# A change to a kernel

A Trainium2 kernel in raw Bass. Each change is traced through the code before it is run; then its result is given, and at the end why.

## The inputs

From the reference program:

~~~python
D_MODEL = 1024
BATCH = 1
SEQ = 128
DEPTH = 1
DEC_BATCH = 1
DEC_SEQ = 1024
PAST_LEN = 128
GRID_W = 64
D_MIX = D_MODEL
D_POOL = D_MIX // 2
POOL_WINDOWS = (2, 4, 8, 16)
POOL_GROUP = D_POOL // len(POOL_WINDOWS)
D_SSM = D_MIX - D_POOL
SSM_P = 16
SSM_G = D_SSM // SSM_P
SSM_N = 64
D_FF = 4 * D_MODEL
EPS = 1e-6
kernel_name = "hybrid_pool_s5_dit_prefix_step"
F32 = jnp.float32
_drawn_inputs = setup_inputs
def setup_inputs(seed: int = 0) -> dict:
    key = jax.random.key(seed)
    ks = iter(jax.random.split(key, 40))
    def nrm(shape, scale):
        return jax.random.normal(next(ks), shape, F32) * scale
    n_idx = jnp.arange(SSM_N, dtype=F32)
    return {
        "x_prompt": nrm((BATCH, SEQ, D_MODEL), 1.0),
        "x_sample": nrm((DEC_BATCH, DEC_SEQ, D_MODEL), 1.0),
        "state_ssm": nrm((DEC_BATCH, DEPTH, 2, SSM_G, SSM_N, 2), 0.3),
        "c": nrm((DEC_BATCH, D_MODEL), 1.0),
        "c_ctx": nrm((D_MODEL,), 1.0),
        "norm_mix": 1.0 + nrm((DEPTH, D_MODEL), 0.02),
        "norm_mlp": 1.0 + nrm((DEPTH, D_MODEL), 0.02),
        "w_ada": nrm((DEPTH, D_MODEL, 6 * D_MODEL), 0.5 * D_MODEL ** -0.5),
        "b_ada": nrm((DEPTH, 6 * D_MODEL), 0.02),
        "w_in": nrm((DEPTH, D_MODEL, D_MIX), D_MODEL ** -0.5),
        "w_out": nrm((DEPTH, D_MIX, D_MODEL), D_MIX ** -0.5),
        "pool_w": nrm((DEPTH, len(POOL_WINDOWS), POOL_GROUP, POOL_GROUP), POOL_GROUP ** -0.5),
        "pool_scale": 1.0 + nrm((DEPTH, D_POOL), 0.1),
        "ssm_a_re": -0.5 + nrm((DEPTH, 2, SSM_G, SSM_N), 0.01),
        "ssm_a_im": math.pi * n_idx + nrm((DEPTH, 2, SSM_G, SSM_N), 0.01),
        "ssm_log_dt": jax.random.uniform(next(ks), (DEPTH, 2, SSM_G), F32,
                                         math.log(1e-3), math.log(1e-1)),
        "ssm_b_re": nrm((DEPTH, 2, SSM_G, SSM_N, SSM_P), (0.5 / SSM_P) ** 0.5),
        "ssm_b_im": nrm((DEPTH, 2, SSM_G, SSM_N, SSM_P), (0.5 / SSM_P) ** 0.5),
        "ssm_c_re": nrm((DEPTH, 2, SSM_G, SSM_P, SSM_N), (0.5 / SSM_N) ** 0.5),
        "ssm_c_im": nrm((DEPTH, 2, SSM_G, SSM_P, SSM_N), (0.5 / SSM_N) ** 0.5),
        "ssm_d": nrm((DEPTH, SSM_G, SSM_P), 1.0),
        "ssm_w_glu": nrm((DEPTH, D_SSM, D_SSM), D_SSM ** -0.5),
        "w_mlp1": nrm((DEPTH, D_MODEL, D_FF), D_MODEL ** -0.5),
        "w_mlp2": nrm((DEPTH, D_FF, D_MODEL), D_FF ** -0.5),
        "norm_out": 1.0 + nrm((D_MODEL,), 0.02),
    }
def setup_inputs(seed=0):
    import zlib
    import numpy as np
    out = dict(_drawn_inputs(seed))
    spreads = {}
    factors = {'state_ssm': 4.738,
     'norm_mix': 3.119,
     'norm_mlp': 6.582,
     'pool_scale': 2.874,
     'ssm_a_re': 4.353,
     'ssm_c_re': 5.579,
     'ssm_c_im': 5.411,
     'norm_out': 2.856}
    for name, (base, spread) in spreads.items():
        noise = np.random.default_rng([zlib.crc32(name.encode()), seed]).standard_normal(out[name].shape)
        drawn = base * np.exp(spread * noise) if base else spread * noise
        out[name] = __import__('jax').numpy.asarray(drawn.astype(out[name].dtype))
    for name, factor in factors.items():
        out[name] = (out[name] * factor).astype(out[name].dtype)
    return out
~~~

## The kernel

This version passes the check below. Parts that the changes do not touch are left out, as marked.

~~~python
import concourse.bass as bass
from concourse import mybir
F32 = mybir.dt.float32
F32R = mybir.dt.float32r
ALU = mybir.AluOpType
ACT = mybir.ActivationFunctionType
P = 128
D = 1024
KB = D // P
LAT, CTX = 1024, 128
T = LAT + CTX
TT = T // P
TG = 384
NG = T // TG
L = 8
CL, CC = LAT // L, CTX // L
CH = CL + CC
G, N, SP = 32, 64, 16
Q = 2 * G
DFF = 4 * D
FC = 256
NFC = DFF // FC
ROWS, GW = 16, 64
EPS = 1e-6
MAGIC = 1.5 * 2.0 ** 23
TWO_PI = (6.28125, 1.93500518798828125e-3, 3.0199159819e-7)
PITCH = GW + 8
PADDED = 31 * PITCH + 8
CPAD = CTX + 16
KBYTE = 1024
RESERVED = 16 * KBYTE + 128
def build(nc, x_prompt, x_sample, state_ssm, c, c_ctx, norm_mix, norm_mlp, w_ada, b_ada, w_in, w_out, pool_w,
          pool_scale, ssm_a_re, ssm_a_im, ssm_log_dt, ssm_b_re, ssm_b_im, ssm_c_re, ssm_c_im, ssm_d,
          ssm_w_glu, w_mlp1, w_mlp2, norm_out, inv_count, y_prompt, y_sample, new_state):
    V, S, PE, GP = nc.vector, nc.scalar, nc.tensor, nc.gpsimd
    def at(name, shape, offset, dt=F32):
        return nc.alloc_sbuf_tensor_at(name, list(shape), dt, offset=offset)
    R_X, R_W, R_RAW, R_A, R_U, R_P, R_S, R_C = (RESERVED + k * 512 for k in (0, 144, 208, 240, 304, 340, 376, 395))
    XH = at("x_hi", [P, KB, T], R_X, F32R)
    XL = at("x_lo", [P, KB, T], R_X + 36 * KBYTE, F32R)
    WH = [at(f"w_hi{i}", [P, 1024], R_W + i * 8 * KBYTE, F32R) for i in range(4)]
    WL = [at(f"w_lo{i}", [P, 1024], R_W + i * 8 * KBYTE + 4 * KBYTE, F32R) for i in range(4)]
    RAW = [at(f"raw{i}", [P, 1024], R_RAW + i * 4 * KBYTE) for i in range(4)]
    XS = [at(f"x_tile{i}", [P, D], R_W + (16 + 4 * i) * KBYTE if i < 2 else R_A + 4 * (i - 1) * KBYTE) for i in range(TT)]
    B2 = at("b_bar_turned", [P, Q, SP], R_W + 24 * KBYTE)
    WB = at("to_state", [P, Q, P], R_A)
    SQ0 = at("square_dump0", [P, D], R_A)
    HT0 = [at(f"h_tile{i}", [P, KB, P], R_S + i * 4 * KBYTE) for i in range(2)]
    PROJ = [at(f"proj{i}", [P, T], R_U + 9 * KBYTE + i * 4608) for i in range(2)]
    POOL = at("pool_in", [P, 4, T], R_P)
    U = at("u_chunks", [P, G, CH], R_U)
    BX = at("b_re_im", [P, Q, SP], R_P)
    BY = at("b_im_re", [P, Q, SP], R_P + 4 * KBYTE)
# ... lines 54 to 56 left out
    def tiny(name, shape):
        n = 4
        for x in shape[1:]:
            n *= x
        small[0] += (n + 31) // 32 * 32
        return at(name, shape, small[0] - (n + 31) // 32 * 32)
    VEC = tiny("vector_rows", [36, P])
    LDT = tiny("log_dt", [Q, 1])
    DT = tiny("dt", [Q, 1])
    AR, AI, EX, TH, KT, RT = (tiny(n, [Q, N]) for n in ("a_re", "a_im", "growth", "angle", "turns", "rest"))
    SR, SH, C0, NR, DEN, RD = (tiny(n, [Q, N]) for n in ("sine", "half_sine", "cosine", "nom", "den", "rden"))
    M1, M2, M3, M4 = (tiny(f"m{i}", [Q, N]) for i in range(4))
    TAB = tiny("tables", [Q, 4, P])
    ZR, ZS, ZT, ZU = (tiny(n, [P, Q]) for n in ("z_re", "z_im_signed", "z_re_signed", "z_im_neg"))
    ZI = tiny("z_im", [P, Q])
    SGN = tiny("sign", [P, 1])
    TB = tiny("b_tmp", [P, Q, SP])
    TW = [tiny(f"to_state_tmp{i}", [P, G, SP]) for i in range(2)]
    PT = [tiny(f"pow_tmp{i}", [P, 4, Q]) for i in range(2)]
    assert small[0] <= R_P
    B1 = at("b_bar", [P, Q, SP], R_C)
    PR = at("pow_re", [P, L + 1, Q], R_C + 4096)
    PI = at("pow_im", [P, L + 1, Q], R_C + 6400)
    ID = at("identity", [P, P], R_C + 8704)
    AQ = at("a8_im_signed", [P, Q], R_C + 9216)
    FIN = at("ctx_final", [P, Q], R_C + 9472)
    ADA = [at(f"ada_cols{i}", [P, 2, KB], R_C + 9728 + 64 * i) for i in range(4)]
    COL = at("vector_cols", [P, 36], R_C + 9984)
    EPSB = at("eps", [P, 1], R_C + 10144)
    CSG = at("c_sign", [P, 1], R_C + 10176)
    ONE = at("ones", [1, 2], R_C + 10208)
    STAT = [at(f"stat{i}", [P, TT], R_C + 10240 + 64 * i) for i in range(3)]
    H = at("states", [P, 2, G, CH], R_X)
    CA = at("from_state", [P, Q, P], R_X + 36 * KBYTE)
    ROW2 = at("ada_row2", [2, 512], R_X + 68 * KBYTE)
    BIAS2 = at("ada_bias2", [1, 512], R_X + 70 * KBYTE)
    C1 = at("c_signed", [P, Q, SP], R_W)
    C2 = at("c_turned", [P, Q, SP], R_W + 4 * KBYTE)
    PAD = [at(f"padded{i}", [P, PADDED + CPAD], o) for i, o in enumerate((R_W + 16 * KBYTE, R_S))]
    TP, TQ = (at(f"pair_{n}", [P, 2, 8, CH // 2], R_W + k * KBYTE) for n, k in (("p", 8), ("q", 13)))
    LOC = at("local", [P, G, P], R_W + 8 * KBYTE)
    o = R_W + 8 * KBYTE + 2 * 9536
    PS_, QS_, RS_ = (at(f"step_{n}", [P, 2, Q], o + 512 * k) for k, n in enumerate("pqr"))
    A2R, A2I = (at(f"a16_{n}", [P, Q], o + 4608 + 256 * k) for k, n in enumerate(("re", "im_signed")))
    DD = at("d_diag", [SP, G, SP], o + 1536)
    ST = at("state_rows", [Q, N, 2], o + 1536 + 2048)
    STR = at("state_rows_split", [Q, 2, N], o + 1536 + 2560)
    KK = at("kernels", [SP, G, 15, SP], R_A)
    CT = at("ca_tmp", [P, G, SP], R_A + 30 * KBYTE)
    EST = [at(f"pooled{i}", [P, TG], R_S + i * 1536) for i in range(2)]
    CS = at("c_rows", [P, 8, 3, N], R_X + 36 * KBYTE)
    PWS = at("pool_w_sb", [P, 4, P], R_S + 3072)
    INV = at("inv_count_b", [P, T], R_W + 16 * KBYTE + 9536)
    Y = at("y_chunks", [P, G, CH], R_P)
    ACC = at("acc", [P, TT, D], R_A)
    o3 = R_A + 36 * KBYTE
    YR = at("y_rows", [P, 4, T], o3)
    YH = at("y_hi", [P, 4, TG], o3 + 18 * KBYTE, F32R)
    YL = at("y_lo", [P, 4, TG], o3 + 24 * KBYTE, F32R)
    MP = at("pooled_rows", [P, 4, TG], R_S + 3072)
    STO = at("state_out", [Q, N, 2], R_S + 9216)
    SZ = [at(f"sigmoid{i}", [P, TG], o3 + 30 * KBYTE + 1536 * i) for i in range(2)]
    SO = at("ssm_out", [P, TG], o3 + 33 * KBYTE)
    GB = at("gate_b", [P, 2, D], R_C)
    FH = at("f_hi", [P, 2, T], o3, F32R)
    FL = at("f_lo", [P, 2, T], o3 + 9 * KBYTE, F32R)
    RL = [at(f"relu{i}", [P, TG], o3 + 18 * KBYTE + 1536 * i) for i in range(2)]
    FT = [at(f"f_tmp{i}", [P, TG], o3 + 21 * KBYTE + 1536 * i) for i in range(2)]
    BT = [at(f"gated{i}", [P, 512], o3 + 24 * KBYTE + 2048 * i) for i in range(4)]
    HT1 = [at(f"h1_tile{i}", [P, KB, P], o3 + 24 * KBYTE + i * 4 * KBYTE) for i in range(2)]
    XN = [at(f"xn_tile{i}", [P, D], o3 + i * 4 * KBYTE) for i in range(2)]
    NO = at("norm_out_b", [P, D], o3 + 32 * KBYTE)
    SQ = at("square_dump", [P, D], o3 + 36 * KBYTE)
    SQ1 = at("square_dump1", [P, D], o3 + 8 * KBYTE)
    BT3 = [at(f"gated3_{i}", [P, 512], R_S + 3072 + 2048 * i) for i in range(3)]
    BANK = [nc.alloc_psum_tensor(f"bank{i}", [P, 512], F32) for i in range(8)]
    def scratch(name, shape):
        return nc.dram_tensor(name, shape, F32, kind="Internal").ap()
    UD, YD, MD = scratch("u_rows", (512, T)), scratch("ssm_rows", (512, T)), scratch("pool_rows", (512, T))
    GD = scratch("gates", (2, 2, D))
    names = ["raw0", "raw1", "raw2", "raw3", "ada_used", "w_hi", "w_split", "mm_act", "mm_dve", "ev_act",
             "ev_dve", "vec_in", "dtab_in", "b_in", "bias0_in", "xt0", "xt1", "xt2", "xt3", "xt4", "xt5", "xt6", "xt7", "xt8", "id_ready", "id_zero", "sgn_ready",
             "dve", "pe_small", "col_ready", "silu_done", "ada_mm", "row_ready", "ada_cols",
             "tab_dt", "tab_e", "tab_th", "tab_sin", "wbt", "wbt_mm", "wb_ready", "sq", "root", "xn", "tr", "aff_d", "aff_a",
             "h_hi", "h_lo", "ud_w0", "ud_w1", "ud_w2", "ud_w3", "u_in0", "u_in1", "st_in",
             "cs_in", "inv_in", "dd_in", "dd_ready", "c_mm", "c_ready", "h0_mm", "h_init", "pad_zero", "pooled",
             "ca", "ca_ready", "sc_p", "sc_r", "sc_h", "cx_h", "gates_w", "bias2_in", "pw_in",
             "md_w0", "md_w1", "kk_mm", "kk_ready", "loc_in", "yd_w", "yr0", "yr1", "yr2", "mp_in",
             "y_split_hi", "y_split", "so", "mix_hi", "mix_pool", "mix_ready", "gb_in",
             "acc_in", "acc", "filled", "f_ready", "fin_mm", "fin_ready", "fin_out", "no_in", "y_final",
             "out_w", "acts", "tabs", "ada0", "sqr"]
    sem = {n: nc.alloc_semaphore(n) for n in names}
    s = type("Sems", (), sem)
    x_in = [s.xt0, s.xt1, s.xt2, s.xt3, s.xt4, s.xt5, s.xt6, s.xt7, s.xt8]
    N_ADA0, N_IN, N_ADA2, N_GLU, N_OUT = 16, 8, 32, 2, 8
    FIRST_IN = N_ADA0
    FIRST_ADA2 = FIRST_IN + N_IN
    FIRST_GLU = FIRST_ADA2 + N_ADA2
    FIRST_OUT = FIRST_GLU + N_GLU
    FIRST_MLP = FIRST_OUT + N_OUT
    raw_in = [s.raw0, s.raw1, s.raw2, s.raw3]
    PARTS = [1, 0, 2, 3, 4, 5]
    def raw_landed(eng, n):
        eng.wait_ge(raw_in[n % 4], 16 * (n // 4 + 1))
    def w_slot(w):
        if w < N_IN:
            return w % 2
        v = w - N_IN
        return v % 4 if v < 4 else (v + 2) % 4
# ... lines 166 to 170 left out
    xp_v = x_prompt[0].rearrange("(c j) d -> j c d", j=L)
    ys_v = y_sample[0].rearrange("(c j) d -> c j d", j=L)
    yp_v = y_prompt[0].rearrange("(c j) d -> j c d", j=L)
    A_STRAIGHT = 96
    B_STRAIGHT = 72
    def y_split(g):
        if g == NG - 1:
            return YH[:], YL[:]
        cols = slice((g + 1) * TG, (g + 2) * TG)
        return XH[:, 4:KB, cols], XL[:, 4:KB, cols]
    def turn_banks(t, odd):
        return (BANK[4], BANK[5]) if t % 2 == 0 else (BANK[odd], BANK[odd + 1])
    LAG = 3
    def grid(buf, r0, r1, shift=0):
        o = (r0 + 8) * PITCH + 8
        return buf[:, o:o + (r1 - r0) * PITCH].rearrange("p (r c) -> p r c", c=PITCH)[:, :, shift:shift + GW]
    def ctx(buf, lo, hi):
        return buf[:, PADDED + 8 + lo:PADDED + 8 + hi]
    def pool_window(dve, tt, then, copy, gi):
        w = 2 << gi
        dve.wait_ge(s.pad_zero, 2 * gi + 2)
        dve.wait_ge(s.ev_act, 3 * gi + 3)
        a_, b_ = PAD
        lat_in = POOL[:, gi, 0:LAT].rearrange("p (r c) -> p r c", c=GW)
# ... lines 195 to 206 left out
        for st in range(gi + 1):
# ... lines 208 to 211 left out
            a_, b_ = b_, a_
        dve.wait_ge(s.inv_in, 16 * (gi + 1))
        then(tt(grid(a_, 0, ROWS), grid(a_, 0, ROWS), INV[:, 0:LAT].rearrange("p (r c) -> p r c", c=GW), ALU.mult))
        then(tt(ctx(sums, 0, CTX), ctx(sums, 0, CTX), INV[:, LAT:T], ALU.mult))
        then(tt(lat_in, grid(a_, 0, ROWS), lat_in, ALU.subtract))
        tt(POOL[:, gi, LAT:T], ctx(sums, 0, CTX), POOL[:, gi, LAT:T], ALU.subtract).then_inc(s.pooled, 1)
        dve.wait_ge(s.pooled, gi + 1)
    block = nc.Block()
    block.__enter__()
    def lat_j3(ap):
        return ap.rearrange("p (j c) -> p j c", c=CL)
    uds = [s.ud_w0, s.ud_w1, s.ud_w2, s.ud_w3]
    @block.sync
    def _(sp):
        def free(n):
            m = n - 4
            if m < 0:
                return
            if m < FIRST_IN:
                sp.wait_ge(s.ada_used, m + 1)
            elif m < FIRST_ADA2:
                sp.wait_ge(s.w_split, m - FIRST_IN + 1)
            elif m < FIRST_GLU:
                sp.wait_ge(s.ada_used, N_ADA0 + m - FIRST_ADA2 + 1)
            else:
                sp.wait_ge(s.w_split, N_IN + m - FIRST_GLU + 1)
        def load(n, dst, src):
            free(n)
            sp.dma_start(dst, src).then_inc(raw_in[n % 4], 16)
        def load_ada(n, i):
            part, k = PARTS[i // KB], i % KB
            load(n, RAW[n % 4][:], ada_v[:, k, part * D:(part + 1) * D])
# ... lines 244 to 252 left out
        for half in range(2):
            sp.wait_ge(uds[2 * half], 16)
            sp.wait_ge(uds[2 * half + 1], 16)
            g0 = 16 * half
            ud = UD[g0 * SP:(g0 + 16) * SP, :].rearrange("(g p) t -> p g t", p=SP)
            for j in range(L):
                dst = U[j * SP:(j + 1) * SP, g0:g0 + 16, :]
                sp.dma_start(dst[:, :, 0:CL], ud[:, :, j * CL:(j + 1) * CL]).then_inc(s.u_in0 if half == 0 else s.u_in1, 16)
                sp.dma_start(dst[:, :, CL:CH], ud[:, :, LAT + j * CC:LAT + (j + 1) * CC])\
                  .then_inc(s.u_in0 if half == 0 else s.u_in1, 16)
        sp.wait_ge(s.mm_act, 24)
        for k, src in enumerate((ssm_c_re, ssm_c_im, ssm_c_re)):
            sp.dma_start(CS[:, :, k, :], src[0].rearrange("d (b g) p n -> (g p) (d b) n", g=8)).then_inc(s.cs_in, 16)
        sp.wait_ge(s.pooled, 4)
        sp.dma_start(DD[:].rearrange("p g c -> p (g c)"), ssm_d[0].rearrange("g p -> (g p)").partition_broadcast(SP)).then_inc(s.dd_in, 16)
        for i in range(4, N_ADA2):
            load_ada(FIRST_ADA2 + i, N_ADA0 + i)
        for i in range(N_GLU):
            n = FIRST_GLU + i
            load(n, RAW[n % 4][:].rearrange("p (k f) -> p k f", k=2), glu_v[:, 2 * i:2 * i + 2, :])
        for i in range(2):
            n = FIRST_OUT + i
            load(n, RAW[n % 4][:], w_out[0, i * P:(i + 1) * P, :])
        sp.wait_ge(s.loc_in, 16 * L)
        sp.wait_ge(s.ca_ready, 2 * L)
        sp.dma_start(ACC[:, 0:L, :], xs_v).then_inc(s.acc_in, 16)
        sp.wait_ge(s.ev_act, 84)
        yd = YD.rearrange("(g p) t -> p g t", p=SP)
        for j in range(L):
            src = Y[j * SP:(j + 1) * SP, :, :]
            sp.dma_start(yd[:, :, j * CL:(j + 1) * CL], src[:, :, 0:CL]).then_inc(s.yd_w, 16)
            sp.dma_start(yd[:, :, LAT + j * CC:LAT + (j + 1) * CC], src[:, :, CL:CH]).then_inc(s.yd_w, 16)
        for j in range(L):
            sp.dma_start(ACC[j * CC:(j + 1) * CC, L, :], xp_v[j]).then_inc(s.acc_in, 16)
        sp.wait_ge(s.yd_w, 16 * 16)
        yds = YD.rearrange("(k p) t -> p k t", p=P)
        for g, q in enumerate((s.yr0, s.yr1, s.yr2)):
            sp.dma_start(YR[:, :, g * TG:(g + 1) * TG], yds[:, :, g * TG:(g + 1) * TG]).then_inc(q, 16)
        sp.wait_ge(s.fin_ready, 1)
        sp.dma_start(new_state[0, 0].rearrange("d g n r -> (d g) (n r)"), STO[:].rearrange("q n r -> q (n r)")).then_inc(s.fin_out, 16)
        for i in range(2, N_OUT):
            n = FIRST_OUT + i
            load(n, RAW[n % 4][:], w_out[0, i * P:(i + 1) * P, :])
        with sp.Fori(0, NFC) as ch:
            for i in range(4):
                n = FIRST_MLP + i
                sp.wait_ge(s.w_split, ch * 4 + (N_IN + n - 4 - FIRST_GLU + 1))
                if i < 2:
                    dst, src = RAW[n % 4][:].rearrange("p (k f) -> p k f", k=4), w1_v[:, 4 * i:4 * i + 4, bass.ds(ch * FC, FC)]
                else:
                    dst, src = RAW[n % 4][:], w_mlp2[0, bass.ds(ch * FC + (i - 2) * P, P), :]
                sp.dma_start(dst, src).then_inc(raw_in[n % 4], 16)
        for t in range(TT):
            sp.wait_ge(s.y_final, t + 1)
            if t < L:
                sp.dma_start(ys_v[:, t, :], ACC[:, t, :]).then_inc(s.out_w, 16)
            else:
                for j in range(L):
                    sp.dma_start(yp_v[j], ACC[j * CC:(j + 1) * CC, t, :]).then_inc(s.out_w, 16)
        sp.wait_ge(s.out_w, 16 * (2 * L))
        sp.wait_ge(s.fin_out, 16)
    @block.gpsimd
    def _(gp):
# ... lines 316 to 325 left out
        for t in range(TT):
            if t < L:
                gp.dma_start(XS[t][:], xs_v[:, t, :]).then_inc(x_in[t], 16)
            else:
                for j in range(L):
                    gp.dma_start(XS[t][j * CC:(j + 1) * CC, :], xp_v[j]).then_inc(x_in[t], 16)
        def window_setup(gi):
            if gi:
                gp.wait_ge(s.pooled, gi)
            for i in range(2):
                GP.memset(PAD[i][:], 0.0).then_inc(s.pad_zero, 1)
                gp.wait_ge(s.pad_zero, 2 * gi + i + 1)
            gp.dma_start(INV[:], inv_count[gi].partition_broadcast(P)).then_inc(s.inv_in, 16)
        gp.wait_ge(s.wbt, 2 * L)
        for gi in range(4):
            window_setup(gi)
        gp.wait_ge(s.pooled, 4)
        gp.dma_start(PWS[:], pool_w[0].rearrange("i c d -> c i d")).then_inc(s.pw_in, 16)
        gp.wait_ge(s.mm_act, 56)
        gp.wait_ge(s.c_ready, 16)
        n = 0
# ... lines 347 to 357 left out
                GP.tensor_tensor(CT[:], C2[:, q0:q0 + G, :], pi, ALU.mult).then_inc(s.ca, 1)
                n += 1
                gp.wait_ge(s.ca, 2 * n)
                GP.tensor_tensor(out, out, CT[:], ALU.add).then_inc(s.ca_ready, 1)
        gp.wait_ge(s.ca_ready, 2 * L)
        gp.wait_ge(s.dd_in, 16)
        GP.tensor_tensor(DD[:], DD[:], ID[0:SP, 0:SP].unsqueeze(1).to_broadcast([SP, G, SP]), ALU.mult).then_inc(s.dd_ready, 1)
        gp.wait_ge(s.kk_ready, 16)
        gp.wait_ge(s.filled, 4)
        kv = KK[:].rearrange("p g e c -> p g (e c)")
        for j in range(L):
            gp.dma_start(LOC[j * SP:(j + 1) * SP, :, :], kv[:, :, (L - 1 - j) * SP:(L - 1 - j) * SP + P]).then_inc(s.loc_in, 16)
        gp.wait_ge(s.gates_w, 16 * 2 * 2)
        gp.wait_ge(s.cx_h, 1)
        gp.dma_start(GB[:].rearrange("p a d -> p (a d)"), GD[0].rearrange("a d -> (a d)").partition_broadcast(P)).then_inc(s.gb_in, 16)
        gp.wait_ge(s.md_w0, 16 * 6)
        gp.wait_ge(s.md_w1, 16 * 6)
        mds = MD.rearrange("(k p) t -> p k t", p=P)
        for g in range(NG):
            if g:
                gp.wait_ge(s.mix_pool, g)
            gp.dma_start(MP[:], mds[:, :, g * TG:(g + 1) * TG]).then_inc(s.mp_in, 16)
        gp.wait_ge(s.acc_in, 16 * (L + 1))
        for i in range(B_STRAIGHT):
            o_ = i % 18
            gp.wait_ge(s.ev_dve, i + 1)
            a = ACC[:, o_ // 2, (o_ % 2) * 512:(o_ % 2) * 512 + 512]
            if i:
                gp.wait_ge(s.acc, i)
            GP.tensor_tensor(a, a, BT3[i % 3][:], ALU.add).then_inc(s.acc, 1)
        gp.wait_ge(s.ev_dve, B_STRAIGHT)
        gp.dma_start(GB[:].rearrange("p a d -> p (a d)"), GD[1].rearrange("a d -> (a d)").partition_broadcast(P)).then_inc(s.gb_in, 16)
        gp.wait_ge(s.tr, 2 * TT)
        gp.dma_start(NO[:], norm_out.partition_broadcast(P)).then_inc(s.no_in, 16)
        with gp.Fori(0, NFC) as ch:
            for i in range(18):
                gp.wait_ge(s.ev_dve, ch * 18 + (B_STRAIGHT + i + 1))
# ... lines 395 to 398 left out
    def _(act):
# ... lines 400 to 414 left out
        act.wait_ge(s.col_ready, 1)
        S.activation(COL[:, 0:16], COL[:, 0:16], ACT.Silu).then_inc(s.silu_done, 1)
        act.wait_ge(s.tab_th, 2)
        S.activation(SR[:], RT[:], ACT.Sin).then_inc(s.tab_sin, 1)
        S.activation(SH[:], RT[:], ACT.Sin, scale=0.5).then_inc(s.tab_sin, 1)
        def stats(t, src, dump, base):
            S.activation(dump, src, ACT.Square, accum_out=STAT[0][:, t:t + 1]).then_inc(s.sq, 1)
            act.wait_ge(s.sq, base + t + 1)
            S.activation(STAT[1][:, t:t + 1], STAT[0][:, t:t + 1], ACT.Sqrt, bias=EPSB[:], scale=1.0 / D).then_inc(s.root, 1)
        def affine(t, ht, ada, base):
            cond = 0 if t < L else 1
            act.wait_ge(s.tr, base + t + 1)
            if base + t >= 2:
                act.wait_ge(s.h_lo, base + t - 1)
            for k in range(4, KB):
                S.activation(ht[t % 2][:, k, :], turn_banks(t, 6 if base else 2)[1][:, (k - 4) * P:(k - 3) * P], ACT.Identity,
                             scale=ADA[ada][:, cond, k:k + 1], bias=ADA[ada + 1][:, cond, k:k + 1]).then_inc(s.aff_a, 1)
        def round_hi(t, ht, base):
            act.wait_ge(s.aff_a, 4 * (base + t + 1))
            act.wait_ge(s.aff_d, 4 * (base + t + 1))
            S.activation(XH[:, :, t * P:(t + 1) * P], ht[t % 2][:], ACT.Copy).then_inc(s.h_hi, 1)
        def split_hi(w, n):
            raw_landed(act, n)
            if w < N_IN:
                if w >= 2:
                    act.wait_ge(s.mm_act, 3 * (w - 1))
            elif w == N_IN:
                act.wait_ge(s.mm_act, 68)
            elif w < N_IN + 4:
                act.wait_ge(s.mm_act, 84)
                if w == N_IN + 3:
                    act.wait_ge(s.cx_h, 1)
            elif w in (N_IN + 6, N_IN + 7):
                act.wait_ge(s.mm_act, A_STRAIGHT)
            else:
                act.wait_ge(s.mm_dve, 18 * max((w - N_IN - 4) // 2, 1))
            S.activation(WH[w_slot(w)][:], RAW[n % 4][:], ACT.Copy).then_inc(s.w_hi, 1)
        act.wait_ge(s.tabs, 2)
        for t in range(TT):
# ... lines 454 to 456 left out
        for part in range(2):
            for hf in range(2):
                act.wait_ge(s.ada_mm, part + 1)
                if n_row:
                    act.wait_ge(s.ada_cols, n_row)
                S.activation(ROW0[:], BANK[2 * part + hf][0:2, :], ACT.Copy).then_inc(s.row_ready, 1)
                n_row += 1
        for t in range(TT):
# ... lines 465 to 470 left out
        uds = [s.ud_w0, s.ud_w1, s.ud_w2, s.ud_w3]
        a = 0
        for mb in range(KB):
            for g in range(NG):
                act.wait_ge(s.mm_act, a + 1)
                src = BANK[a % 4][:, 0:TG]
                if mb < 4:
# ... lines 478 to 481 left out
                    if g < 2:
                        S.activation(dl[:, 3 * g:3 * g + 3, :], src.rearrange("p (j c) -> p j c", c=CL), ACT.Copy).then_inc(s.ev_act, 1)
                    else:
                        S.activation(dl[:, 6:8, :], src[:, 0:256].rearrange("p (j c) -> p j c", c=CL), ACT.Copy).then_inc(s.acts, 1)
                        S.activation(dst[:, LAT:T].rearrange("p (c j) -> p j c", j=L),
                                     src[:, 256:384].rearrange("p (j c) -> p j c", c=CC), ACT.Copy).then_inc(s.ev_act, 1)
                else:
                    if mb >= 6:
                        act.wait_ge(uds[mb - 6], 16)
                    if a == 12:
                        act.wait_ge(s.wbt, 2 * L)
                    S.activation(PROJ[mb % 2][:, g * TG:(g + 1) * TG], src, ACT.Copy).then_inc(s.ev_act, 1)
                a += 1
            if mb >= 4:
                act.wait_ge(s.ev_act, a)
                act.dma_start(UD[(mb - 4) * P:(mb - 3) * P, :], PROJ[mb % 2][:]).then_inc(uds[mb - 4], 16)
            if mb == 4:
                for b in range(16):
# ... lines 500 to 502 left out
            if mb + 2 < KB:
                split_hi(mb + 2, FIRST_IN + mb + 2)
        act.wait_ge(s.mm_act, 24)
        for b in range(32):
            g0, d = 2 * (b // 2), b % 2
            act.wait_ge(s.mm_act, a + 1)
            src = BANK[a % 4][:, 0:2 * CH].rearrange("p (g c) -> p g c", g=2)
            hs = H[:, d, g0:g0 + 2, :]
            fin = FIN[:, d * G + g0:d * G + g0 + 2].unsqueeze(2)
            if d == 0:
                S.activation(hs[:, :, 1:CL], src[:, :, 0:CL - 1], ACT.Copy).then_inc(s.acts, 1)
                S.activation(hs[:, :, CL + 1:CH], src[:, :, CL:CH - 1], ACT.Copy).then_inc(s.acts, 1)
                S.activation(fin, src[:, :, CH - 1:CH], ACT.Copy).then_inc(s.ev_act, 1)
            else:
                S.activation(hs[:, :, CL - 1:0:-1], src[:, :, 1:CL], ACT.Copy).then_inc(s.acts, 1)
                S.activation(hs[:, :, CH - 1:CL:-1], src[:, :, CL + 1:CH], ACT.Copy).then_inc(s.acts, 1)
                S.activation(fin, src[:, :, CL:CL + 1], ACT.Copy).then_inc(s.ev_act, 1)
            a += 1
        for b in range(8):
# ... lines 522 to 528 left out
        for k in range(8):
            part, hf = k // 2, k % 2
            act.wait_ge(s.ada_mm, 3 + k)
            if k < 7:
                act.dma_start(BIAS2[:], b_ada[:, 2 * D + 512 * (k + 1):2 * D + 512 * (k + 2)]).then_inc(s.bias2_in, 16)
            if k in (1, 2, 7):
                act.wait_ge(s.gates_w, {1: 16, 2: 32, 7: 48}[k])
            S.activation(ROW2[:], BANK[4 + k % 2][0:2, :], ACT.Copy).then_inc(s.row_ready, 1)
            if part in (0, 3):
                act.wait_ge(s.row_ready, 5 + k)
                act.dma_start(GD[part // 3, :, hf * 512:hf * 512 + 512], ROW2[:]).then_inc(s.gates_w, 16)
            else:
                act.wait_ge(s.ada_cols, 3 + k)
                cols = BANK[7][:, 64 + 8 * (k % 4):72 + 8 * (k % 4)].rearrange("p (k a) -> p a k", a=2)
                dst = ADA[3 if part == 1 else 2][:, :, 4 * hf:4 * hf + 4]
                S.activation(dst, cols, ACT.Copy).then_inc(s.acts, 1)
        act.wait_ge(uds[2], 16)
        for b in range(16):
            act.wait_ge(s.kk_mm, b + 1)
            S.activation(KK[:, 2 * b:2 * b + 2].rearrange("p g e c -> p (g e c)"), BANK[6 + b % 2][0:SP, 0:480], ACT.Copy)\
             .then_inc(s.kk_ready, 1)
        mdw = [s.md_w0, s.md_w1]
        def map_out(i, a):
            gi, g = i // NG, i % NG
            act.wait_ge(s.mm_act, a + 1)
            if i >= 2:
                act.wait_ge(mdw[i % 2], 16 * (i // 2))
            S.activation(EST[i % 2][:], BANK[a % 4][:, 0:TG], ACT.Copy, scale=COL[:, 32 + gi:33 + gi]).then_inc(s.ev_act, 1)
            act.wait_ge(s.ev_act, a + 1)
            act.dma_start(MD[gi * P:(gi + 1) * P, g * TG:(g + 1) * TG], EST[i % 2][:]).then_inc(mdw[i % 2], 16)
        for i in range(4 * NG):
            map_out(i, a)
            a += 1
        split_hi(N_IN, FIRST_GLU)
        for b in range(16):
            act.wait_ge(s.mm_act, a + 1)
            S.activation(Y[:, 2 * b:2 * b + 2, :].rearrange("p g c -> p (g c)"), BANK[a % 4][:, 0:2 * CH], ACT.Gelu_apprx_tanh)\
             .then_inc(s.ev_act, 1)
            a += 1
        for w in range(1, 4):
            split_hi(N_IN + w, FIRST_GLU + w)
        for g in range(NG):
            act.wait_ge(s.mp_in, 16 * (g + 1))
            S.activation(XH[:, 0:4, g * TG:(g + 1) * TG], MP[:], ACT.Copy).then_inc(s.mix_hi, 1)
        for g, q in enumerate((s.yr0, s.yr1, s.yr2)):
            act.wait_ge(q, 16)
            S.activation(y_split(g)[0], YR[:, :, g * TG:(g + 1) * TG], ACT.Copy).then_inc(s.y_split_hi, 1)
        for w in range(4, 6):
            split_hi(N_IN + w, FIRST_GLU + w)
        for g in range(NG):
            for m in range(4):
                act.wait_ge(s.mm_act, a + 1)
                if a - 84 >= 2:
                    act.wait_ge(s.so, a - 84 - 1)
                S.activation(SZ[a % 2][:], BANK[a % 4][:, 0:TG], ACT.Sigmoid).then_inc(s.ev_act, 1)
                a += 1
        assert a == A_STRAIGHT
        for w in range(6, N_GLU + N_OUT + 2):
            split_hi(N_IN + w, FIRST_GLU + w)
# ... lines 588 to 596 left out
        def w_hi_loop(ch, i, ahead):
            w, n = W1 + i + 4 * ahead, FIRST_MLP + i + 4 * ahead
            act.wait_ge(raw_in[n % 4], ch * 16 + 16 * (n // 4 + 1))
            if i >= 2:
                act.wait_ge(s.mm_dve, ch * 18 + B_STRAIGHT)
            else:
                act.wait_ge(s.mm_act, ch * 6 + (A_STRAIGHT + 6))
            S.activation(WH[w_slot(w)][:], RAW[n % 4][:], ACT.Copy).then_inc(s.w_hi, 1)
        def act_chunk(ch, last=False):
            for i in range(6):
                if i in (2, 3):
                    w_hi_loop(ch, i, 0)
                act.wait_ge(s.mm_act, ch * 6 + (A_STRAIGHT + i + 1))
                if i >= 2:
                    act.wait_ge(s.f_ready, ch * 6 + (i - 1))
                S.activation(RL[i % 2][:], BANK[i % 4][:, 0:TG], ACT.Relu).then_inc(s.ev_act, 1)
            if not last:
                for i in range(2):
                    w_hi_loop(ch, i, 1)
# ... lines 616 to 624 left out
    def _(dve):
        count = [0]
        def then(ins):
            count[0] += 1
            ins.then_inc(s.dve, 1)
            dve.wait_ge(s.dve, count[0])
        tt, ts, stt = V.tensor_tensor, V.tensor_scalar, V.scalar_tensor_tensor
# ... lines 632 to 639 left out
        then(ts(KT[:], TH[:], 0.15915494309189535, MAGIC, ALU.mult, ALU.add))
        V.tensor_scalar(KT[:], KT[:], MAGIC, None, ALU.subtract).then_inc(s.tab_th, 1)
        dve.wait_ge(s.tab_th, 1)
        then(stt(RT[:], KT[:], -TWO_PI[0], TH[:], ALU.mult, ALU.add))
# ... lines 644 to 646 left out
        dve.wait_ge(s.pe_small, 1)
        V.tensor_copy(COL[:], BANK[7][:, 0:36]).then_inc(s.col_ready, 1)
        dve.wait_ge(s.tab_sin, 2)
        then(tt(C0[:], SH[:], SH[:], ALU.mult))
# ... lines 651 to 689 left out
        def zq(z):
            return z[:].unsqueeze(2).to_broadcast([P, Q, SP])
# ... lines 692 to 711 left out
        def normed(t, src, dst, base):
            dve.wait_ge(s.root, base + t + 1)
            then(V.reciprocal(STAT[2][:, t:t + 1], STAT[1][:, t:t + 1]))
            ts(dst, src, STAT[2][:, t:t + 1], None, ALU.mult).then_inc(s.xn, 1)
        def affine(t, ht, ada, base):
            cond = 0 if t < L else 1
            dve.wait_ge(s.tr, base + t + 1)
            if base + t >= 2:
                dve.wait_ge(s.h_lo, base + t - 1)
            for k in range(4):
                ts(ht[t % 2][:, k, :], turn_banks(t, 6 if base else 2)[0][:, k * P:(k + 1) * P], ADA[ada][:, cond, k:k + 1],
                   ADA[ada + 1][:, cond, k:k + 1], ALU.mult, ALU.add).then_inc(s.aff_d, 1)
        def round_lo(t, ht, base):
            dve.wait_ge(s.h_hi, base + t + 1)
            tt(XL[:, :, t * P:(t + 1) * P], ht[t % 2][:], XH[:, :, t * P:(t + 1) * P].bitcast(F32), ALU.subtract).then_inc(s.h_lo, 1)
        def split_lo(w, n):
            dve.wait_ge(s.w_hi, w + 1)
            tt(WL[w_slot(w)][:], RAW[n % 4][:], WH[w_slot(w)][:].bitcast(F32), ALU.subtract).then_inc(s.w_split, 1)
        def ada_scale(dst, cols, norm, hf):
            for cond in range(2):
                then(stt(dst[:, cond, 4 * hf:4 * hf + 4], cols[:, cond, :], 1.0,
                         COL[:, norm + 4 * hf:norm + 4 * hf + 4], ALU.add, ALU.mult))
# ... lines 734 to 761 left out
        then(ts(AQ[N:P, :], PI[N:P, L, :], -1.0, None, ALU.mult))
        dve.wait_ge(s.mm_act, 24)
        dve.wait_ge(s.pe_small, 3)
        h0 = BANK[6][:, 0:Q]
# ... lines 766 to 786 left out
        for k in range(4):
            dve.wait_ge(s.ev_act, 24 + 8 * (k + 1))
            then(chunk_step(8 * k, slice(1, CH - 2, 2), slice(2, CH, 2)))
        for d in range(2):
# ... lines 791 to 795 left out
        def at_slot(v, i):
            return v[:, :, :, bass.ds(i, 1)] if not isinstance(i, int) else v[:, :, :, i:i + 1]
# ... lines 798 to 820 left out
        for k in range(4):
            chunk_step(8 * k, slice(0, CH - 1, 2), slice(1, CH, 2)).then_inc(s.filled, 1)
            dve.wait_ge(s.filled, k + 1)
        end = H[:, :, :, CH - 1]
# ... lines 825 to 827 left out
        then(tt(qs[0:N], end[N:P], aqv[N:P], ALU.mult))
        then(tt(qs[N:P], end[0:N], aqv[0:N], ALU.mult))
        then(tt(fin, fin, ps, ALU.add))
        tt(fin, fin, qs, ALU.add).then_inc(s.cx_h, 1)
        dve.wait_ge(s.acts, 4 + 64 + 4)
        for cond in range(2):
            then(stt(ADA[2][:, cond, :], ADA[2][:, cond, :], 1.0, COL[:, 24:32], ALU.add, ALU.mult))
        split_lo(N_IN, FIRST_GLU)
        dve.wait_ge(s.fin_mm, 1)
        V.tensor_copy(STO[:], BANK[6][0:Q, 0:P].rearrange("q (r n) -> q n r", r=2)).then_inc(s.fin_ready, 1)
        for w in range(1, 4):
            split_lo(N_IN + w, FIRST_GLU + w)
        for g in range(NG):
            cols = slice(g * TG, (g + 1) * TG)
            dve.wait_ge(s.mix_hi, g + 1)
            tt(XL[:, 0:4, cols], MP[:], XH[:, 0:4, cols].bitcast(F32), ALU.subtract).then_inc(s.mix_pool, 1)
        def gate_out(i):
            o_ = i % 18
            if o_ in (2, 8) and i >= 18:
                w = 4 + 2 * (i // 18) + (0 if o_ == 2 else 1)
                split_lo(N_IN + w, FIRST_GLU + w)
            cond = 0 if o_ // 2 < L else 1
            dve.wait_ge(s.mm_dve, i + 1)
            if i >= 3:
                dve.wait_ge(s.acc, i - 2)
            tt(BT3[i % 3][:], BANK[i % 4][:], GB[:, cond, (o_ % 2) * 512:(o_ % 2) * 512 + 512], ALU.mult).then_inc(s.ev_dve, 1)
        dve.wait_ge(s.gb_in, 16)
        dve.wait_ge(s.mix_pool, NG)
        for i in range(18):
            gate_out(i)
            if i in (11, 14, 17):
                g = (i - 11) // 3
                dve.wait_ge(s.y_split_hi, g + 1)
                tt(y_split(g)[1], YR[:, :, g * TG:(g + 1) * TG], y_split(g)[0].bitcast(F32), ALU.subtract).then_inc(s.y_split, 1)
        for w in range(4, 6):
            split_lo(N_IN + w, FIRST_GLU + w)
        a = 0
        for g in range(NG):
            cols = slice(g * TG, (g + 1) * TG)
            for m in range(4):
                dve.wait_ge(s.ev_act, 84 + a + 1)
                if a:
                    dve.wait_ge(s.mix_ready, a)
                tt(SO[:], SZ[a % 2][:], YR[:, m, cols], ALU.mult).then_inc(s.so, 1)
                dve.wait_ge(s.so, a + 1)
                then(V.tensor_copy(XH[:, 4 + m, cols], SO[:]))
                tt(XL[:, 4 + m, cols], SO[:], XH[:, 4 + m, cols].bitcast(F32), ALU.subtract).then_inc(s.mix_ready, 1)
                a += 1
        for i in range(18, B_STRAIGHT - 18):
# ... lines 877 to 892 left out
        def lo_loop(ch, i, ahead):
            w, n = W1 + i + 4 * ahead, FIRST_MLP + i + 4 * ahead
            dve.wait_ge(s.w_hi, ch * 4 + (w + 1))
            tt(WL[w_slot(w)][:], RAW[n % 4][:], WH[w_slot(w)][:].bitcast(F32), ALU.subtract).then_inc(s.w_split, 1)
        def square(ch, i):
            g, m = i // 2, i % 2
            cols = slice(g * TG, (g + 1) * TG)
            dve.wait_ge(s.ev_act, ch * 6 + (A_STRAIGHT + i + 1))
            dve.wait_ge(s.mm_dve, ch * 18 + (B_STRAIGHT - 18 + 6 * (g + 1)))
            if i >= 2:
                dve.wait_ge(s.f_ready, ch * 6 + (i - 1))
            tt(FT[i % 2][:], RL[i % 2][:], RL[i % 2][:], ALU.mult).then_inc(s.sqr, 1)
            dve.wait_ge(s.sqr, ch * 12 + (2 * i + 1))
            V.tensor_copy(FH[:, m, cols], FT[i % 2][:]).then_inc(s.sqr, 1)
            dve.wait_ge(s.sqr, ch * 12 + (2 * i + 2))
            tt(FL[:, m, cols], FT[i % 2][:], FH[:, m, cols].bitcast(F32), ALU.subtract).then_inc(s.f_ready, 1)
        def gate(ch, i):
            cond = 0 if i // 2 < L else 1
            dve.wait_ge(s.mm_dve, ch * 18 + (B_STRAIGHT + i + 1))
            dve.wait_ge(s.acc, ch * 18 + (B_STRAIGHT + max(i - 3, 0)))
            tt(BT[i % 4][:], BANK[(6 + i) % 4][:], GB[:, cond, (i % 2) * 512:(i % 2) * 512 + 512], ALU.mult).then_inc(s.ev_dve, 1)
        dve.wait_ge(s.gb_in, 32)
        def chunk(ch, last=False):
            for i in range(6):
                square(ch, i)
                if i in (3, 4):
                    lo_loop(ch, i - 1, 0)
            for i in range(18):
                gate(ch, i)
                if not last and i in (2, 6):
                    lo_loop(ch, 0 if i == 2 else 1, 1)
                if last and i >= 5 and i % 2 == 1:
                    final(i // 2 - 2)
        def final(t):
            dve.wait_ge(s.root, 2 * TT + t + 1)
            then(V.reciprocal(STAT[2][:, t:t + 1], STAT[1][:, t:t + 1]))
            stt(ACC[:, t, :], ACC[:, t, :], STAT[2][:, t:t + 1], NO[:], ALU.mult, ALU.mult).then_inc(s.y_final, 1)
        with dve.Fori(0, NFC - 1) as ch:
            chunk(ch)
# ... lines 932 to 936 left out
    def _(pe):
        mm = PE.matmul
        def three(out, stat, mov, first, last):
            (sh_, sl), (mh, ml) = stat, mov
            mm(out, sh_, mh, start=first, stop=False)
            mm(out, sh_, ml, start=False, stop=False)
            return mm(out, sl, mh, start=False, stop=last)
# ... lines 944 to 946 left out
        def ada_unit(n, banks, k):
            raw_landed(pe, n)
            cv = COL[:, 0:16].rearrange("p (a k) -> p a k", a=2)[:, :, k]
            for hf in range(2):
                last = mm(BANK[banks[hf]][0:2, :], cv, RAW[n % 4][:, hf * 512:hf * 512 + 512], start=(k == 0), stop=False)
            last.then_inc(s.ada_used, 1)
# ... lines 953 to 972 left out
        def turn_tile(t, src, base):
            pe.wait_ge(s.xn, base + t + 1)
            if t >= 2:
                pe.wait_ge(s.aff_d, 4 * (base + t - 1))
                pe.wait_ge(s.aff_a, 4 * (base + t - 1))
            for k in range(KB):
                last = PE.transpose(turn_banks(t, 6 if base else 2)[k // 4][:, (k % 4) * P:(k % 4 + 1) * P], src[:, k * P:(k + 1) * P], ID[:])
            last.then_inc(s.tr, 1)
# ... lines 981 to 983 left out
        def bank_free(a):
            if a >= 4:
                pe.wait_ge(s.ev_act, a - 3)
            else:
                pe.wait_ge(s.row_ready, a + 1)
        for mb in range(KB):
# ... lines 990 to 992 left out
            for g in range(NG):
# ... lines 994 to 996 left out
                for k in range(KB):
                    last = three(BANK[a % 4][:, 0:TG], (wh[:, k], wl[:, k]),
                                 (XH[:, k, g * TG:(g + 1) * TG], XL[:, k, g * TG:(g + 1) * TG]), k == 0, k == KB - 1)
                last.then_inc(s.mm_act, 1)
                a += 1
            if mb == 4:
# ... lines 1003 to 1009 left out
        for b in range(32):
# ... lines 1011 to 1017 left out
            for i in range(2):
                last = mm(BANK[a % 4][:, i * CH:(i + 1) * CH], WB[:, d * G + g0 + i, :], U[:, g0 + i, :], start=True, stop=True)
            last.then_inc(s.mm_act, 1)
            a += 1
            if b == 3:
# ... lines 1023 to 1062 left out
        for b in range(16):
            if b >= 2:
                pe.wait_ge(s.kk_ready, b - 1)
            else:
                pe.wait_ge(s.acts, 72)
            for i in range(2):
# ... lines 1069 to 1074 left out
                last = mm(o[:, 128:240], B1[:, g, :], CA[:, g, 0:112], start=False, stop=True, skip_group_check=True)
            last.then_inc(s.kk_mm, 1)
        def channel_map(i, a):
            gi, g = i // NG, i % NG
            bank_free(a)
            pe.wait_ge(s.pooled, gi + 1)
            out, src = BANK[a % 4], POOL[:, gi, :]
            lat = src[:, 0:LAT].rearrange("p (c j) -> p j c", j=L)
            if g < 2:
                last = mm(lat_j3(out[:, 0:TG]), PWS[:, gi, :], lat[:, 3 * g:3 * g + 3, :], start=True, stop=True)
            else:
                mm(lat_j3(out[:, 0:256]), PWS[:, gi, :], lat[:, 6:8, :], start=True, stop=True)
                last = mm(out[:, 256:384].rearrange("p (j c) -> p j c", c=CC), PWS[:, gi, :],
                          src[:, LAT:T].rearrange("p (c j) -> p j c", j=L), start=True, stop=True)
            last.then_inc(s.mm_act, 1)
        pe.wait_ge(s.pw_in, 16)
        for i in range(4 * NG):
            channel_map(i, a)
            a += 1
        pe.wait_ge(s.loc_in, 16 * L)
        for b in range(16):
            pe.wait_ge(s.filled, b // 4 + 1)
            bank_free(a)
            for i in range(2):
# ... lines 1099 to 1103 left out
                last = mm(o[:, CL:CH], CA[:, G + g, :], H[:, 1, g, CH - 1:CL - 1:-1], start=False, stop=True,
                          skip_group_check=True)
            last.then_inc(s.mm_act, 1)
            a += 1
        pe.wait_ge(s.cx_h, 1)
# ... lines 1109 to 1195 left out
_INS = ["x_prompt", "x_sample", "state_ssm", "c", "c_ctx", "norm_mix", "norm_mlp", "w_ada", "b_ada", "w_in", "w_out",
        "pool_w", "pool_scale", "ssm_a_re", "ssm_a_im", "ssm_log_dt", "ssm_b_re", "ssm_b_im", "ssm_c_re", "ssm_c_im",
        "ssm_d", "ssm_w_glu", "w_mlp1", "w_mlp2", "norm_out"]
_OUTS = [(1, CTX, D), (1, LAT, D), (1, 1, 2, G, N, 2)]
def _inverse_counts():
    import numpy as np
    def span(n, w):
        t = np.arange(n)
        return np.clip(t + w // 2, 0, n) - np.clip(t - w // 2, 0, n)
    out = np.empty((4, T), np.float32)
    for i in range(4):
        w = 2 << i
        out[i, :LAT] = (1.0 / np.outer(span(ROWS, w), span(GW, w))).ravel()
        out[i, LAT:] = 1.0 / span(CTX, w)
    return out
def kernel(**inputs):
    import numpy as np
    import concourse.bacc as bacc
    from concourse.bass_utils import run_bass_kernel_spmd
    nc = bacc.Bacc("TRN2", target_bir_lowering=False, num_devices=1)
    arrays = {f"in_{n}": np.ascontiguousarray(inputs[n]) for n in _INS}
    arrays["in_inv_count"] = _inverse_counts()
    args = [nc.dram_tensor(n, a.shape, mybir.dt.from_np(a.dtype), kind="ExternalInput").ap() for n, a in arrays.items()]
    outs = [nc.dram_tensor(f"out_{i}", shape, F32, kind="ExternalOutput").ap() for i, shape in enumerate(_OUTS)]
    build(nc, *args, *outs)
    r = run_bass_kernel_spmd(nc, [arrays], core_ids=[0])
    return tuple(r.results[0][f"out_{i}"] for i in range(len(_OUTS)))
~~~

## The check

Each version is built for the chip and then run in the instruction-level simulator with its race detector on. The run must end, and the outputs must be finite and agree with the reference within bounds. A version can fail by a data race, a semaphore race, a deadlock, NaN or inf, wrong values, a read of memory that it has not written, or a refusal by the build. The simulator fills memory that was never written with NaN and refuses most reads of bytes that still belong to an earlier tile.

## Change 1, to the kernel above

~~~diff
--- before.py
+++ after.py
@@ -103,17 +103,15 @@
     STR = at("state_rows_split", [Q, 2, N], o + 1536 + 2560)
     KK = at("kernels", [SP, G, 15, SP], R_A)
     CT = at("ca_tmp", [P, G, SP], R_A + 30 * KBYTE)
-    EST = [at(f"pooled{i}", [P, TG], R_S + i * 1536) for i in range(2)]
     CS = at("c_rows", [P, 8, 3, N], R_X + 36 * KBYTE)
     PWS = at("pool_w_sb", [P, 4, P], R_S + 3072)
     INV = at("inv_count_b", [P, T], R_W + 16 * KBYTE + 9536)
-    Y = at("y_chunks", [P, G, CH], R_P)
+    Y = at("y_chunks", [P, G, CH], R_U)
     ACC = at("acc", [P, TT, D], R_A)
     o3 = R_A + 36 * KBYTE
     YR = at("y_rows", [P, 4, T], o3)
     YH = at("y_hi", [P, 4, TG], o3 + 18 * KBYTE, F32R)
     YL = at("y_lo", [P, 4, TG], o3 + 24 * KBYTE, F32R)
-    MP = at("pooled_rows", [P, 4, TG], R_S + 3072)
     STO = at("state_out", [Q, N, 2], R_S + 9216)
     SZ = [at(f"sigmoid{i}", [P, TG], o3 + 30 * KBYTE + 1536 * i) for i in range(2)]
     SO = at("ssm_out", [P, TG], o3 + 33 * KBYTE)
@@ -132,7 +130,7 @@
     BANK = [nc.alloc_psum_tensor(f"bank{i}", [P, 512], F32) for i in range(8)]
     def scratch(name, shape):
         return nc.dram_tensor(name, shape, F32, kind="Internal").ap()
-    UD, YD, MD = scratch("u_rows", (512, T)), scratch("ssm_rows", (512, T)), scratch("pool_rows", (512, T))
+    UD, YD = scratch("u_rows", (512, T)), scratch("ssm_rows", (512, T))
     GD = scratch("gates", (2, 2, D))
     names = ["raw0", "raw1", "raw2", "raw3", "ada_used", "w_hi", "w_split", "mm_act", "mm_dve", "ev_act",
              "ev_dve", "vec_in", "dtab_in", "b_in", "bias0_in", "xt0", "xt1", "xt2", "xt3", "xt4", "xt5", "xt6", "xt7", "xt8", "id_ready", "id_zero", "sgn_ready",
@@ -141,7 +139,7 @@
              "h_hi", "h_lo", "ud_w0", "ud_w1", "ud_w2", "ud_w3", "u_in0", "u_in1", "st_in",
              "cs_in", "inv_in", "dd_in", "dd_ready", "c_mm", "c_ready", "h0_mm", "h_init", "pad_zero", "pooled",
              "ca", "ca_ready", "sc_p", "sc_r", "sc_h", "cx_h", "gates_w", "bias2_in", "pw_in",
-             "md_w0", "md_w1", "kk_mm", "kk_ready", "loc_in", "yd_w", "yr0", "yr1", "yr2", "mp_in",
+             "kk_mm", "kk_ready", "loc_in", "yd_w", "yr0", "yr1", "yr2",
              "y_split_hi", "y_split", "so", "mix_hi", "mix_pool", "mix_ready", "gb_in",
              "acc_in", "acc", "filled", "f_ready", "fin_mm", "fin_ready", "fin_out", "no_in", "y_final",
              "out_w", "acts", "tabs", "ada0", "sqr"]
@@ -282,12 +280,13 @@
             src = Y[j * SP:(j + 1) * SP, :, :]
             sp.dma_start(yd[:, :, j * CL:(j + 1) * CL], src[:, :, 0:CL]).then_inc(s.yd_w, 16)
             sp.dma_start(yd[:, :, LAT + j * CC:LAT + (j + 1) * CC], src[:, :, CL:CH]).then_inc(s.yd_w, 16)
-        for j in range(L):
-            sp.dma_start(ACC[j * CC:(j + 1) * CC, L, :], xp_v[j]).then_inc(s.acc_in, 16)
         sp.wait_ge(s.yd_w, 16 * 16)
+        sp.wait_ge(s.mix_pool, NG)
         yds = YD.rearrange("(k p) t -> p k t", p=P)
         for g, q in enumerate((s.yr0, s.yr1, s.yr2)):
             sp.dma_start(YR[:, :, g * TG:(g + 1) * TG], yds[:, :, g * TG:(g + 1) * TG]).then_inc(q, 16)
+        for j in range(L):
+            sp.dma_start(ACC[j * CC:(j + 1) * CC, L, :], xp_v[j]).then_inc(s.acc_in, 16)
         sp.wait_ge(s.fin_ready, 1)
         sp.dma_start(new_state[0, 0].rearrange("d g n r -> (d g) (n r)"), STO[:].rearrange("q n r -> q (n r)")).then_inc(s.fin_out, 16)
         for i in range(2, N_OUT):
@@ -370,13 +369,6 @@
         gp.wait_ge(s.gates_w, 16 * 2 * 2)
         gp.wait_ge(s.cx_h, 1)
         gp.dma_start(GB[:].rearrange("p a d -> p (a d)"), GD[0].rearrange("a d -> (a d)").partition_broadcast(P)).then_inc(s.gb_in, 16)
-        gp.wait_ge(s.md_w0, 16 * 6)
-        gp.wait_ge(s.md_w1, 16 * 6)
-        mds = MD.rearrange("(k p) t -> p k t", p=P)
-        for g in range(NG):
-            if g:
-                gp.wait_ge(s.mix_pool, g)
-            gp.dma_start(MP[:], mds[:, :, g * TG:(g + 1) * TG]).then_inc(s.mp_in, 16)
         gp.wait_ge(s.acc_in, 16 * (L + 1))
         for i in range(B_STRAIGHT):
             o_ = i % 18
@@ -542,23 +534,12 @@
                 cols = BANK[7][:, 64 + 8 * (k % 4):72 + 8 * (k % 4)].rearrange("p (k a) -> p a k", a=2)
                 dst = ADA[3 if part == 1 else 2][:, :, 4 * hf:4 * hf + 4]
                 S.activation(dst, cols, ACT.Copy).then_inc(s.acts, 1)
-        act.wait_ge(uds[2], 16)
-        for b in range(16):
-            act.wait_ge(s.kk_mm, b + 1)
-            S.activation(KK[:, 2 * b:2 * b + 2].rearrange("p g e c -> p (g e c)"), BANK[6 + b % 2][0:SP, 0:480], ACT.Copy)\
-             .then_inc(s.kk_ready, 1)
-        mdw = [s.md_w0, s.md_w1]
-        def map_out(i, a):
-            gi, g = i // NG, i % NG
-            act.wait_ge(s.mm_act, a + 1)
-            if i >= 2:
-                act.wait_ge(mdw[i % 2], 16 * (i // 2))
-            S.activation(EST[i % 2][:], BANK[a % 4][:, 0:TG], ACT.Copy, scale=COL[:, 32 + gi:33 + gi]).then_inc(s.ev_act, 1)
-            act.wait_ge(s.ev_act, a + 1)
-            act.dma_start(MD[gi * P:(gi + 1) * P, g * TG:(g + 1) * TG], EST[i % 2][:]).then_inc(mdw[i % 2], 16)
-        for i in range(4 * NG):
-            map_out(i, a)
-            a += 1
+        for gi in range(4):
+            act.wait_ge(s.mm_act, a + NG)
+            for g in range(NG):
+                S.activation(POOL[:, gi, g * TG:(g + 1) * TG], BANK[a % 4][:, 0:TG], ACT.Copy, scale=COL[:, 32 + gi:33 + gi])\
+                 .then_inc(s.ev_act, 1)
+                a += 1
         split_hi(N_IN, FIRST_GLU)
         for b in range(16):
             act.wait_ge(s.mm_act, a + 1)
@@ -568,8 +549,7 @@
         for w in range(1, 4):
             split_hi(N_IN + w, FIRST_GLU + w)
         for g in range(NG):
-            act.wait_ge(s.mp_in, 16 * (g + 1))
-            S.activation(XH[:, 0:4, g * TG:(g + 1) * TG], MP[:], ACT.Copy).then_inc(s.mix_hi, 1)
+            S.activation(XH[:, 0:4, g * TG:(g + 1) * TG], POOL[:, :, g * TG:(g + 1) * TG], ACT.Copy).then_inc(s.mix_hi, 1)
         for g, q in enumerate((s.yr0, s.yr1, s.yr2)):
             act.wait_ge(q, 16)
             S.activation(y_split(g)[0], YR[:, :, g * TG:(g + 1) * TG], ACT.Copy).then_inc(s.y_split_hi, 1)
@@ -840,7 +820,7 @@
         for g in range(NG):
             cols = slice(g * TG, (g + 1) * TG)
             dve.wait_ge(s.mix_hi, g + 1)
-            tt(XL[:, 0:4, cols], MP[:], XH[:, 0:4, cols].bitcast(F32), ALU.subtract).then_inc(s.mix_pool, 1)
+            tt(XL[:, 0:4, cols], POOL[:, :, cols], XH[:, 0:4, cols].bitcast(F32), ALU.subtract).then_inc(s.mix_pool, 1)
         def gate_out(i):
             o_ = i % 18
             if o_ in (2, 8) and i >= 18:
@@ -852,7 +832,6 @@
                 dve.wait_ge(s.acc, i - 2)
             tt(BT3[i % 3][:], BANK[i % 4][:], GB[:, cond, (o_ % 2) * 512:(o_ % 2) * 512 + 512], ALU.mult).then_inc(s.ev_dve, 1)
         dve.wait_ge(s.gb_in, 16)
-        dve.wait_ge(s.mix_pool, NG)
         for i in range(18):
             gate_out(i)
             if i in (11, 14, 17):
~~~

### Trace

1. Hunks in order.
 - Buffers: `EST` goes; `Y` moves from `R_P` to `R_U`; `MP` goes.
 - DRAM: `MD` goes.
 - Semaphores: `md_w0`, `md_w1`, `mp_in` go.
 - Sync: the eight `ACC[..., L, :]` loads move below the `YR` loads; a wait `mix_pool >= NG` is added before `YR`.
 - GpSimd: the `MD` to `MP` loads and the `md_w` waits go.
 - ScalarE, first hunk: out go `wait_ge(uds[2], 16)`, the 16-trip `kk_mm`/`KK`/`kk_ready` loop, `map_out` and its loop. In comes a loop over 4 `gi` that waits `a + NG` and writes three `POOL[:, gi, ...]` slices.
 - ScalarE, second hunk: `XH[:, 0:4]` is rounded from `POOL`, with no `mp_in` wait.
 - VectorE: `XL[:, 0:4]` is formed from `POOL`; `wait_ge(s.mix_pool, NG)` before `gate_out` goes.

2. Layout, offsets in KiB from `RESERVED`: R_X 0, R_W 72, R_RAW 104, R_A 120, R_U 152, R_P 170, R_S 188, R_C 197.5. `U` and the new `Y` are 32*144*4 bytes = 18 KiB, both 152 to 170. `POOL` is 170 to 188. `ACC` is 120 to 156, so its row block `L` is 152 to 156. `YR` is 156 to 174, `YH` 174 to 180, `YL` 180 to 186, `SZ` 186 to 189, `SO` 189 to 190.5. `BT3` is 191 to 197 and `PWS` 191 to 193.

3. Does `Y` destroy `U` early? Trip b writes `Y[:, 2b:2b+2, :]` after `act.wait_ge(s.mm_act, a + 1)`, the completion of the matmuls of groups 2b and 2b+1. The bytes are those of `U` for the same two groups. The lines of that PE loop that read `U` are partly left out; the printed indexing is per group `g`. On the printed lines later trips use other groups, and the state matmuls on `U` precede them in PE order. Nothing printed contradicts the overlay.

4. Do `ACC[:, L]` and `YR` overwrite `Y` before it is stored? Both are issued after `sp.wait_ge(s.yd_w, 16 * 16)`: 8 trips with two DMAs each give 16 * 16 = 256, the full count, so the stores are done. The Trainium skill's page "DMA: Bandwidth & Descriptors" makes the full completion count the only proof of landing, and it is the full count here. `YR` also covers 170 to 174 of `POOL`; `sp.wait_ge(s.mix_pool, NG)` is three VectorE reads, each behind the matching ScalarE `mix_hi` read. That closes it.

5. `YH` and `YL` cover `POOL` at 174 to 186. ScalarE writes `YH` after `act.wait_ge(q, 16)` on `yr2`, whose DMA is issued after `mix_pool` 3. VectorE writes `YL` after `y_split_hi` 3. `SZ` is written later on ScalarE still. All follow the last `POOL` read.

6. The new map evacuation. At entry a = 24 + 32 = 56. gi = 0 waits `mm_act >= 59` and writes `POOL[:, 0, 0:384]`, `384:768`, `768:1152` from banks 0, 1, 2. The whole-row reads `src[:, 0:LAT]` of maps 56 to 58 are complete by then. gi = 1 waits 62, gi = 3 waits 68 and ends with a = 68. Does batching starve the banks? Map 58 needs `bank_free(58)`, `ev_act >= 55`; map 61 needs 58; both precede the batch that waits on them (gi = 1 starts after `ev_act` 59). No cycle arises from this loop. A ScalarE copy with a `[P,1]` scale, PSUM to SBUF fp32, has the same form as before.

7. Dropped waits. `mp_in` ordered the load of `MP`; the source is now `POOL`, written by ScalarE itself. Between those writes and the `XH` read stand the Y trips; before them only split and Gelu instructions run on that queue, and the last Gelu trips wait for `mm_act` up to 84. PE needs `bank_free(72)`, `ev_act >= 69`, beyond all 68 map evacuations, so `mm_act` 84 implies those evacuations completed. VectorE reads `POOL` behind `mix_hi`. The `mix_pool` wait before `gate_out` guarded `MP` against `BT3`; `MP` is gone. `PWS` under `BT3` is read only by maps earlier than any `mm_dve` matmul in PE order.

8. Sync's new wait: can it close a cycle? `mix_pool` needs `mix_hi`, which sits behind `split_hi` for w = 1 to 3, needing the raw loads `FIRST_GLU + 1` to `FIRST_GLU + 3`. Sync issues those (two GLU, two out) earlier. `acc_in` totals 1 + 8 = 9 DMAs, matching `16 * (L + 1)`. This closes.

9. The removed ScalarE block held more than the round trip. It held
 `act.wait_ge(s.kk_mm, b + 1)` and
 `S.activation(KK[:, 2 * b:2 * b + 2]..., BANK[6 + b % 2][0:SP, 0:480], ACT.Copy).then_inc(s.kk_ready, 1)`.
 Is it re-added anywhere? The replacement is six lines, all about `POOL` and `ev_act`; no other hunk names `KK`, `kk_mm` or `kk_ready`. The hunk header 23 to 12 agrees: 17 lines out, 6 in, 6 of context.

10. Who still waits on `kk_ready`? PE: `if b >= 2: pe.wait_ge(s.kk_ready, b - 1)`. Trips b = 0 and b = 1 wait on `acts >= 72` and run. Trip b = 2 waits for `kk_ready >= 1`. GpSimd: `gp.wait_ge(s.kk_ready, 16)` before the `LOC` DMAs. Could an unprinted line increment it? The removed loop supplied exactly 16, one per PE trip, and the consumers want b - 1 and 16 in all. An extra producer would have let PE overwrite a bank before its copy in the passing version, so the printed counts leave that loop as the producer.

11. Follow it. PE halts at b = 2, so `channel_map` is never issued and `mm_act` stays at 56. ScalarE halts at `mm_act >= 59`. GpSimd halts at `kk_ready >= 16`, so `loc_in` never rises and Sync halts at `loc_in >= 128`. VectorE halts at a later wait such as `mix_hi`, `fin_mm` or `w_hi`. Nobody can advance.

12. Would another fault come first? Unwritten `KK` would be read only by the `LOC` DMAs, which sit behind `kk_ready >= 16` and are never issued. The overlays of `Y`, `YR` and `YH` are past the halt and closed anyway. The certain, first fault on every schedule is the lost `kk_ready` producer, taken out along with the DRAM round trip: a hang is expected.

Verdict before the run: it deadlocks (chance of passing: 2 in 100).

### Result

The version deadlocked.

~~~text
DeadlockException: Deadlock detected!
simulate(): machine quiescent with 60 timeline(s) still parked — deadlock:
  core 0 I-1428: parked on SemWait { wait: SyncWait { sync_type: semaphore, id: 107, ant_name: Some("mm_act"), wait_mode: sem_ge_imm, wait_value: Some(59), wait_reg: None }, receive_overhead_ns: 8 }
  core 0 I-2874: parked on SemWait { wait: SyncWait { sync_type: semaphore, id: 105, ant_name: Some("w_hi"), wait_mode: sem_ge_imm, wait_value: Some(9), wait_reg: None }, receive_overhead_ns: 7 }
[cut]
~~~

## Trying a fix

Steps 9 to 11 found this fault, the lost `kk_ready` producer. `mm_act` 59 is ScalarE's first map batch, `a + NG` with `a` = 56. `w_hi` 9 is VectorE's `split_lo(N_IN, FIRST_GLU)`. The copies must return ahead of the maps.

~~~diff
--- before.py
+++ after.py
@@ -535,4 +535,9 @@
                 dst = ADA[3 if part == 1 else 2][:, :, 4 * hf:4 * hf + 4]
                 S.activation(dst, cols, ACT.Copy).then_inc(s.acts, 1)
+        act.wait_ge(uds[2], 16)
+        for b in range(16):
+            act.wait_ge(s.kk_mm, b + 1)
+            S.activation(KK[:, 2 * b:2 * b + 2].rearrange("p g e c -> p (g e c)"), BANK[6 + b % 2][0:SP, 0:480], ACT.Copy)\
+             .then_inc(s.kk_ready, 1)
         for gi in range(4):
             act.wait_ge(s.mm_act, a + NG)
~~~

Sixteen copies answer PE's sixteen `kk_mm` increments, so `kk_ready` reaches 16, the maps run and `loc_in` can rise. `KK` ends at 150 KiB, below `U`. The risk is in what the hang hid: `Y` over `U`, `POOL` rewritten in place, and the dropped `mp_in` wait. For that last one, `split_hi(N_IN + 3, ...)` still waits for `cx_h`, and `mm_act` 84 covers the matmul reads of `H`. Left-out lines keep some doubt. Chance of passing: 88 in 100.

The patched version passed the check.

The run confirms that the returned loop ends the hang and that `Y` over `U` and `POOL` rewritten in place pass together; the patched version was not run on a chip. The patch cures the fault and keeps the whole removal of the DRAM round trip. It also puts back `act.wait_ge(uds[2], 16)`. The copies must stay ahead of the maps, which PE issues after its `kk_mm` trips.

## Why change 1 failed

The deciding rule, from the code, is that every `kk_ready` wait needs the increments of the copy loop. Before the change that loop, ahead of `map_out` in ScalarE's order, supplied both the count and the `KK` data. A chip would hang too (not run): the Trainium skill's page "Debugging Trainium Hangs" names unsatisfiable semaphore waits as a cause.

The trace in hindsight. The verdict before the run was right, and steps 9 to 11 decided it. One sentence of step 9 is false as written: the semaphore list hunk does name `kk_mm` and `kk_ready`, and the first hunk shows `KK` as context. Those lines only declare the names and the buffer, so step 9's conclusion that no hunk puts the loop back stands. Step 7 also miscounts: only 12 of the 68 `ev_act` increments before the Gelu trips are map evacuations, after 24 and 32 earlier ones; its conclusion stands, since `ev_act >= 69` lies beyond all of them. Step 11 left VectorE's halt open among `mix_hi`, `fin_mm` or `w_hi`; the message settles `w_hi`, the first of these in VectorE's order. Step 10's exclusion of an unprinted `kk_ready` producer was an inference, and the repair bears it out. Step 3 rested on left-out PE lines for `U`; the patched version keeps `Y` over `U` and passed the check. The dropped `uds[2]` wait was listed in step 1 but never followed; the patched version restores it.

To carry over. When a change removes or replaces a block of instructions, list every semaphore incremented in the deleted lines and match each to the waits that remain, since an unrelated producer such as the `KK` copy may sit in the same block.
